# A change to a kernel

A Trainium2 kernel in raw Bass. Each change is traced through the code before it is run; then its result is given, and at the end why.

## The inputs

From the reference program:

~~~python
D_MODEL = 1024
BATCH = 1
SEQ = 2048
DEPTH = 1
MLA_HEADS = 8
MLA_Q_RANK = 256
MLA_KV_RANK = 128
MLA_NOPE_DIM = 64
MLA_ROPE_DIM = 32
MLA_QK_DIM = MLA_NOPE_DIM + MLA_ROPE_DIM
MLA_V_DIM = 64
MLA_WIDTH = MLA_HEADS * MLA_V_DIM
DSA_HEADS = 8
DSA_KV_HEADS = 2
DSA_HEAD_DIM = 64
DSA_WIDTH = DSA_HEADS * DSA_HEAD_DIM
DSA_ROT_DIM = DSA_HEAD_DIM // 4
IDX_HEADS = 8
IDX_DIM = 32
IDX_ROT_DIM = IDX_DIM // 4
INDEX_TOPK_MAX = 256
ROPE_THETA = 500000.0
Q_BLOCK = 128
NORM_EPS = 1e-6
IN_SPLITS = (
    MLA_Q_RANK, MLA_KV_RANK, MLA_ROPE_DIM, MLA_WIDTH,
    DSA_HEADS * DSA_HEAD_DIM, DSA_KV_HEADS * DSA_HEAD_DIM,
    DSA_KV_HEADS * DSA_HEAD_DIM, DSA_WIDTH,
    IDX_HEADS * IDX_DIM, IDX_DIM, IDX_HEADS,
    D_MODEL, D_MODEL,
)
D_IN = sum(IN_SPLITS)
N_MIXERS = 4
EPS = 1e-6
NEG = -1e30
BIG = 1e30
T5_BUCKETS = 32
T5_MAX_DIST = 128
ATTN_HEADS = 16
HEAD_DIM = D_MODEL // ATTN_HEADS
KV_HEADS = 4
GQA = ATTN_HEADS // KV_HEADS
SWA_WINDOW = 128
RWKV_HEAD = 64
def setup_inputs(seed=0):
    out = dict(first_inputs(seed))
    for name, value in second_inputs(seed + 1).items():
        if name != "x":
            out[name + "_2"] = value
    return out
def setup_inputs(seed=0):
    import zlib
    import numpy as np
    out = dict(_drawn_inputs(seed))
    spreads = {}
    factors = {'norm_gain': 8.0,
     'b_merge': 8.0,
     'mla_q_norm': 8.0,
     'mla_kv_norm': 8.0,
     'mla_q_gain': 8.0,
     'mla_k_gain': 8.0,
     'dsa_q_gain': 8.0,
     'dsa_k_gain': 8.0,
     'norm_g_2': 5.798,
     'a_sinks_2': 64.0}
    for name, (base, spread) in spreads.items():
        noise = np.random.default_rng([zlib.crc32(name.encode()), seed]).standard_normal(out[name].shape)
        drawn = base * np.exp(spread * noise) if base else spread * noise
        out[name] = __import__('jax').numpy.asarray(drawn.astype(out[name].dtype))
    for name, factor in factors.items():
        out[name] = (out[name] * factor).astype(out[name].dtype)
    return out
~~~

## The kernel

This version passes the check below. Parts that the changes do not touch are left out, as marked.

~~~python
import math
from contextlib import ExitStack
import numpy as np
import concourse.bass as bass
from concourse import mybir
from concourse.alu_op_type import AluOpType as ALU
F32 = mybir.dt.float32
F32R = mybir.dt.float32r
BF16 = mybir.dt.bfloat16
I32 = mybir.dt.int32
ACT = mybir.ActivationFunctionType
AX = mybir.AxisListType
P = 128
T = 2048
NT = T // P
D = 1024
KD = D // P
GT = 512
NG = T // GT
EPS = 1e-6
H = 8
QK, NOPE, ROPE_M = 96, 64, 32
HD = 64
KV = 2
IDX = 32
# ... lines 26 to 32 left out
WH, WKV, WG = 16, 4, 4
# ... lines 34 to 36 left out
class Sems:
    def __init__(self, nc):
        self.nc, self.live = nc, []
    def __call__(self, name, count=None):
        if count is None:
            self.live.append(self.nc.alloc_semaphore(name=name))
            return self.live[-1]
        return [self(f"{name}{i}") for i in range(count)]
    def end_stage(self):
# ... lines 46 to 51 stand in the diff
    return pe.matmul(out, l[0], r[0], start=False, stop=stop)
FREQS = [(ROPE_M, 0), (ROT_D, ROPE_M // 2), (ROT_I, ROPE_M // 2 + ROT_D // 2)]
# ... lines 54 to 62 left out
PARTS = [(A_COLS, 416 + IDX + H), (C_COLS, GT), (B_COLS, GT)]
# ... lines 64 to 81 left out
def stage_front(nc, sem, ident, a, h_dram, qkT, qbT, kbT, qiT, kiT, va, vb, wi, bias):
    n_slots = 12 * (NT + 2)
    uses = [("X", 0, 0), ("X", 0, 1)] + [front_turn(n) for n in range(n_slots) if front_turn(n) is not None]
    ring = {use: r for r, use in enumerate(uses)}
    place = lambda t, b: 6 * t + BLOCKS.index(b)
    S = 4
    stores_of = lambda z: 96 if BLOCKS[z % 6] == 5 else 32
    stored_until = lambda z: sum(stores_of(y) for y in range(z % S, z, S))
    with ExitStack() as c:
        sb = lambda n, s, d=F32: c.enter_context(nc.sbuf_tensor(f"b_{n}", s, d))
        wh = [sb(f"wh{x}", [P, KD, w], F32R) for x, (_, w) in enumerate(PARTS)]
        wl = [sb(f"wl{x}", [P, KD, w], F32R) for x, (_, w) in enumerate(PARTS)]
        uqs = [sb(f"uq_{n}", [P, 2, H * QK], F32R) for n in ("hi", "lo")]
        ukvs = [sb(f"ukv_{n}", [P, D], F32R) for n in ("hi", "lo")]
        xt = sb("xt", [P, 2, D])
# ... lines 97 to 102 left out
        ch = sb("ch", [P, 3, P], F32R)
# ... lines 104 to 115 left out
        gain = sb("gain", [P, KD])
# ... lines 117 to 119 left out
        ss, ms, sd, rs = (sb(n, [P, NT]) for n in ("ss", "ms", "sd", "rs"))
# ... lines 121 to 129 left out
        raw = [qk[:].rearrange("p a n -> p (a n)")[:, x * D:(x + 1) * D] for x in range(3)] + [
            sq[:, x * D:(x + 1) * D] for x in range(2)]
        slots = len(raw)
        n_w = 3 * KD // 2
        n_raw = n_w + 3
        const_in, gain_in, pos_in, freq_made, w_hi, w_lo, trig_r, trig, ident_made = (
            sem(f"b_{n}") for n in ("const_in", "gain_in", "pos_in", "freq_made", "w_hi", "w_lo", "trig_r", "trig",
                                    "ident_made"))
        bias.start(sem, c, p_u[0:WH, 2, 0:3 * P])
        w_in = sem("b_w_in", n_raw)
        x_in, h_stored = sem("b_x_in", 2), sem("b_h_stored", 2)
# ... lines 141 to 152 left out
        rows = lambda t: slice(t * P, (t + 1) * P)
# ... lines 154 to 159 left out
        def is_turned(eng, use):
            eng.wait_ge(turned, ring[use] + 1)
        def raw_of(x, k):
            return raw[(x * KD + k) // 2 % slots][:, k % 2 * GT:k % 2 * GT + PARTS[x][1]]
# ... lines 164 to 175 left out
            def load_x(t):
                if t >= 2:
                    is_turned(sp, ("X", t - 2, 1))
                sp.dma_start(xt[:, t % 2], a["x"][0][rows(t), :]).then_inc(x_in[t % 2], 16)
# ... lines 180 to 701 left out
    packed = True
# ... lines 703 to 718 left out
    steps, late = [], []
# ... lines 720 to 758 left out
    R, S = layer.depth, layer.split_ring
# ... lines 760 to 764 left out
    ring = lambda n, place: (n_b[n] + n + place) % B
    n_sub = lambda n, s: 4 * n + s
    with ExitStack() as c:
        sb = lambda n, s, d=F32: c.enter_context(nc.sbuf_tensor(f"{tag}_{n}", s, d))
# ... lines 769 to 776 left out
        spread = sb("spread", [P, 2, GT])
# ... lines 778 to 783 left out
        scored, moved, shifted, exped, turned, hi_done, lo_done, multiplied, inverted, inv_turned, spread_done, weighed, out_done = (
            sem(f"{tag}_{n}") for n in ("scored", "moved", "shifted", "exped", "turned", "hi_done",
                                        "lo_done", "multiplied", "inverted", "inv_turned", "spread_done",
                                        "weighed", "out_done"))
        stored, lowered = sem(f"{tag}_stored", 2), sem(f"{tag}_lowered")
        n_s = [sum(-(-k // GT) for u in units[:n] for k in u["keys"]) for n in range(len(units) + 1)]
        output_read = weighed if layer.packed else out_done
        layer.setup(nc, sem, ident, c, dict(exped=exped, inverted=inverted, multiplied=multiplied, moved=moved,
                                            lo_done=lo_done, n_b=n_b, n_s=n_s))
# ... lines 793 to 987 left out
    scale = QK ** -0.5
    def __init__(self, qkT, va, oT, bias_job):
        self.qkT, self.va, self.oT, self.bias_job = qkT, va, oT, bias_job
        self.of = [(h, NG - 1 - g if h % 2 else g) for h in range(H) for g in range(NG)]
        self.units = [dict(keys=[P * (NG * g + s + 1) for s in range(4)],
                           blocks=[(j, max(0, j - 4 * g)) for j in range(4 * g + 4)])
                      for _, g in self.of]
    def setup(self, nc, sem, ident, ctx, sems):
        sb = lambda n, s, d=F32: ctx.enter_context(nc.sbuf_tensor(f"mla_{n}", s, d))
# ... lines 997 to 1032 left out
        for half in range(2):
# ... lines 1034 to 1073 left out
    steps, given = [("W", 0), ("W", 1)], 0
# ... lines 1075 to 1086 left out
        before, after = tiles[n - 1] if n else None, tiles[n - 2] if n >= 2 else None
# ... lines 1088 to 1112 left out
        sb = lambda n, s, d=F32: c.enter_context(nc.sbuf_tensor(f"i_{n}", s, d))
        hT = [sb(f"hT_{n}", [P, NT, KD, P], F32R) for n in ("hi", "lo")]
        ws = sb("ws", [P, KD, P])
        wh = sb("wh", [P, 2, KD, P], F32R)
        wl = sb("wl", [P, 2, KD, P], F32R)
# ... lines 1118 to 1125 left out
        bias = sb("bias", [P, T], BF16)
# ... lines 1127 to 1147 left out
        k_in, stored, bias_in, w_loaded, w_hi, w_split, filled, evacuated = (
            sem(f"i_{n}") for n in ("k_in", "stored", "bias_in", "w_loaded", "w_hi", "w_split", "filled",
                                    "evacuated"))
        q_in, h_in, g_stored = sem("i_q_in", 2), sem("i_h_in", NG), sem("i_g_stored", 2)
        consts, scored, relued, summed, masked, started, signed, stepped, counted, turned, made, fixed = (
            sem(f"i_{n}") for n in ("consts", "scored", "relued", "summed", "masked", "started", "signed",
                                    "stepped", "counted", "turned", "made", "fixed"))
# ... lines 1155 to 1415 left out
class Dsa(Attention):
    scale = HD ** -0.5
    def __init__(self, qbT, kbT, vb, mask, oT):
        self.qbT, self.kbT, self.vb, self.mask, self.oT = qbT, kbT, vb, mask, oT
        self.units = [dict(keys=[P * (t + 1)] * 4, blocks=[(j, 0) for j in range(t + 1)])
                      for t in range(NT) for g in range(KV)]
    def setup(self, nc, sem, ident, ctx, sems):
        sb = lambda n, s, d=F32: ctx.enter_context(nc.sbuf_tensor(f"dsa_{n}", s, d))
        self.nc, self.sems = nc, sems
        self.q = sb("q", [P, 2, H, P], F32R)
        self.k_hi = sb("k_hi", [P, KV, T], F32R)
# ... lines 1427 to 1437 left out
        at = slice(t * P, (t + 1) * P)
        for half in range(2):
# ... lines 1440 to 1448 left out
        at, blocks = slice(group * GT, (group + 1) * GT), slice(4 * group, 4 * group + 4)
# ... lines 1450 to 1468 left out
    def bias(self, n, s, k0, w):
# ... lines 1470 to 1472 left out
    def store(self, n):
        t, g = n // KV, n % KV
        rows = self.oT[g * 4 * HD:(g + 1) * 4 * HD, t * P:(t + 1) * P]
# ... lines 1476 to 1486 left out
class BiasJob:
    pieces = 4
    def __init__(self, nc, ctx, one_hot, table, spread):
        self.nc, self.one_hot, self.table, self.spread = nc, one_hot, table, spread
        self.row = ctx.enter_context(nc.sbuf_tensor("t_row", [WH, 3 * P], F32))
    def start(self, sem, ctx, ps):
        sb = lambda n, s: ctx.enter_context(self.nc.sbuf_tensor(f"t_{n}", s, F32))
        self.hot, self.tab = sb("hot", [32, 3 * P]), sb("tab", [32, WH])
        self.ps = ps
        self.loaded, self.product, self.filled = (sem(f"t_{n}") for n in ("loaded", "product", "filled"))
# ... lines 1497 to 1512 left out
        self.stored = sem("t_stored")
# ... lines 1514 to 1521 left out
CHUNKS = 3
# ... lines 1523 to 1532 left out
def band_block(n):
    m, d = divmod(n, 3)
    u = m - 6
    if d == 0 or not 0 <= u < UNITS or (u < WKV and d == 1):
        return None
# ... lines 1538 to 1544 stand in the diff
        if band_block(n) is not None:
            uses.append(("B",) + band_block(n))
# ... lines 1547 to 1559 stand in the diff
        kh = sb("kh", [P, WKV, 3, P], F32R)
        kl = sb("kl", [P, WKV, 3, P], F32R)
        v = sb("v", [P, 4, WKV, P], F32R)
        probs = sb("probs", [P, 3, 4, 2 * P])
        th = sb("th", [P, 3, 4, P], F32R)
# ... lines 1565 to 1572 stand in the diff
        inv = sb("inv", [P, 3, 4])
        p_p = c.enter_context(nc.psum_tensor("win_p_p", [P, 2, GT], F32))
# ... lines 1575 to 1595 stand in the diff
            eng.wait_ge(released[ring[use] % 3], ring[use] // 3 + 1)
        def is_turned(eng, use):
            eng.wait_ge(turned, ring[use] + 1)
        @block.sync
        def _(sp):
# ... lines 1601 to 1620 stand in the diff
                    load_x(t)
                u = m - 2 * WKV
                if u >= 0:
                    t, g = divmod(u, WKV)
# ... lines 1625 to 1630 stand in the diff
        def _(pool):
            flat = spread.rearrange("h r u -> h (r u)")[:, P - 1:P - 1 + P * (3 * P - 1)]
            toeplitz = flat.rearrange("h (q u) -> q h u", u=3 * P - 1)[:, :, 0:2 * P]
            pool.dma_start(b[:], toeplitz).then_inc(bias_in, 16)
# ... lines 1635 to 1680 left out
        def _(pe):
# ... lines 1682 to 1698 left out
            def project(t, ch, part):
                use = CHUNKS * t + ch
                if part == 0:
                    if ch == 0:
                        free(pe, ("X", t, 0))
                        free(pe, ("X", t, 1))
# ... lines 1705 to 1714 stand in the diff
                t, g = divmod(u, WKV)
# ... lines 1716 to 1770 left out
        def _(act):
# ... lines 1772 to 1829 left out
            def lower_half(u):
# ... lines 1831 to 1833 left out
                nc.scalar.activation(lower[0:HD, u % 2], p_o[HD:P], ACT.Copy).then_inc(lowered, 1)
# ... lines 1835 to 1845 stand in the diff
                    use = n // 4 - 1
                    evacuate(use // CHUNKS, use % CHUNKS)
# ... lines 1848 to 1851 left out
                for use in band_turns(n):
# ... lines 1853 to 1858 stand in the diff
                use = CHUNKS * t + ch
                p = p_p[:, use % 2]
                if ch == 0:
                    dve.wait_ge(v_hi, t + 1)
# ... lines 1863 to 1892 left out
            def largest(u):
# ... lines 1894 to 1898 left out
                for x in range(4):
                    dve.wait_ge(scored, 2 * u + x // 2 + 1)
                    nc.vector.tensor_tensor_reduce(
                        out=probs[:, u % 3, x, k0:], in0=p_s[:, x // 2, x % 2, k0:], in1=b[:, 4 * g + x, k0:],
                        scale=1.0, scalar=sink8[:, 4 * g + x:4 * g + x + 1], op0=ALU.add, op1=ALU.max,
# ... lines 1904 to 1915 left out
            def join(u):
                dve.wait_ge(lowered, u + 1)
                if u >= 2:
                    dve.wait_ge(stored[u % 2], 16 * (u // 2))
                nc.vector.tensor_tensor(ot[0:HD, u % 2], p_o[0:HD], lower[0:HD, u % 2], ALU.add).then_inc(out_done, 1)
            for use in (("X", 0, 0), ("X", 0, 1)):
                turn(use)
# ... lines 1923 to 1934 stand in the diff
                    split_probs(*band_block(n - 1))
# ... lines 1936 to 1943 left out
                if d == 0 and 0 <= m - 7 < UNITS:
# ... lines 1945 to 1965 stand in the diff
        x = sb("x", [P, 2, D])
        junk = sb("junk", [P, D])
        ss, ms, sd = (sb(n, [P, NT]) for n in ("ss", "ms", "sd"))
# ... lines 1969 to 1974 stand in the diff
            sem(f"m_{n}") for n in ("w_hi", "w_lo", "gated", "o_hi", "o_lo", "branched", "weighed", "summed", "a_hi",
                                    "a_lo", "filled", "added", "squared", "meaned", "rooted"))
        block = c.enter_context(nc.Block())
        rows = lambda t: slice(t * P, (t + 1) * P)
# ... lines 1979 to 1984 stand in the diff
            return wh[:, n - KD], wl[:, n - KD]
        @block.sync
        def _(sp):
# ... lines 1988 to 2007 left out
            def load_x(t):
                if t >= 2:
                    sp.wait_ge(stored[t % 2], 16 * (t // 2))
                    sp.wait_ge(squared, t - 1)
                sp.dma_start(x[:, t % 2], residual[rows(t), :]).then_inc(x_in[t % 2], 16)
# ... lines 2013 to 2018 stand in the diff
            for n in range(1, KD):
# ... lines 2020 to 2023 left out
            for n in range(KD, 2 * KD):
# ... lines 2025 to 2030 stand in the diff
            for g in range(2, n_groups + 1):
                for n in range(4 * g, min(4 * g + 4, 4 * n_groups)):
# ... lines 2033 to 2041 stand in the diff
                sp.wait_ge(stored[p], 16 * (NT // 2))
# ... lines 2043 to 2078 left out
        def _(act):
# ... lines 2080 to 2095 left out
            def square(t):
                act.wait_ge(added, t + 1)
                if t >= 1:
                    act.wait_ge(squared, t)
                else:
                    act.wait_ge(w_lo, 2 * KD)
# ... lines 2102 to 2107 stand in the diff
                round_weights(n)
            round_a(0)
            round_o(1)
            for n in range(KD, 2 * KD):
                round_weights(n)
# ... lines 2113 to 2121 stand in the diff
            for n in range(2 * n_groups):
                pool.wait_ge(o_hi, n + 1)
                nc.gpsimd.tensor_tensor(ol[:, n % 2], o[:, n % 2], oh[:, n % 2].bitcast(F32),
                                        ALU.subtract).then_inc(o_lo, 1)
        @block.vector
        def _(dve):
# ... lines 2128 to 2151 left out
            def add(t):
                dve.wait_ge(x_in[t % 2], 16 * (t // 2 + 1))
                dve.wait_ge(filled, t + 1)
                nc.vector.tensor_tensor(x[:, t % 2], p_y[:, t % 2].rearrange("p a b -> p (a b)"), x[:, t % 2],
                                        ALU.add).then_inc(added, 1)
            def mean(t):
                dve.wait_ge(squared, t + 1)
                nc.vector.tensor_scalar(ms[:, t:t + 1], ss[:, t:t + 1], 1.0 / D, EPS, ALU.mult,
                                        ALU.add).then_inc(meaned, 1)
# ... lines 2161 to 2166 stand in the diff
                split_weights(n)
# ... lines 2168 to 2174 left out
            for g in range(1, n_groups + 1):
                if g >= 2 and g < n_groups:
                    for f in range(KD):
# ... lines 2178 to 2236 stand in the diff
                sp.dma_start(x[:, t % 2], x1[rows(t), :]).then_inc(r_in[t % 2], 16)
# ... lines 2238 to 2262 stand in the diff
            load_r(0)
# ... lines 2264 to 2274 left out
        def _(pe):
            def open_group(g):
                pe.wait_ge(h_in[g % 2], 32 * (g // 2 + 1))
                for b in range(BANKS):
# ... lines 2279 to 2286 stand in the diff
                    last.then_inc(z_made, 1)
            def multiply(t):
                g, s = t // 2, slice(t % 2 * P, (t % 2 + 1) * P)
                if t >= 2:
                    pe.wait_ge(added, t - 1)
# ... lines 2292 to 2308 left out
        def _(act):
# ... lines 2310 to 2316 left out
            def round_a(g):
                if g >= 1:
                    act.wait_ge(filled, 2 * g)
                for b in range(BANKS):
                    act.wait_ge(gated, BANKS * g + b + 1)
                    nc.scalar.activation(ah[:, 2 * b:2 * b + 2], a[:, 2 * b:2 * b + 2], ACT.Copy).then_inc(a_hi, 1)
            def square(t):
                act.wait_ge(added, t + 1)
                if t >= 1:
                    act.wait_ge(squared, t)
# ... lines 2327 to 2344 stand in the diff
                square(2 * g - 1)
                round_a(g)
                if g + 1 < n_groups:
# ... lines 2348 to 2360 left out
        def _(dve):
# ... lines 2362 to 2366 left out
            def add(t):
# ... lines 2368 to 2372 left out
                nc.vector.tensor_scalar(ms[:, t:t + 1], ss[:, t:t + 1], 1.0 / D, EPS, ALU.mult,
                                        ALU.add).then_inc(meaned, 1)
            def finish(t):
                dve.wait_ge(rooted, t + 1)
                nc.vector.reciprocal(fs[:, t:t + 1], sd[:, t:t + 1])
# ... lines 2378 to 2398 stand in the diff
                    finish(t)
# ... lines 2400 to 2403 left out
def program(nc, a, out):
    with ExitStack() as c:
        sem = Sems(nc)
        dram = lambda n, *s, d=F32: nc.dram_tensor(f"scratch_{n}", s, d).ap()
        gates = dram("gates", 3072, T)
# ... lines 2409 to 2413 left out
        oaT, obT = dram("oaT", H * HD, T), dram("obT", H * HD, T)
        x1 = dram("x1", T, D)
        h2T, o2T = dram("h2T", 2, P, KD, T), dram("o2T", WH * HD, T)
        spread = dram("spread", WH, P, 3 * P)
        ident = c.enter_context(nc.sbuf_tensor("ident", [P, P], F32))
        rs = c.enter_context(nc.sbuf_tensor("rs_2", [P, NT], F32))
        with ExitStack() as c1:
            bias = BiasJob(nc, c1, a["one_hot"], a["t5_table_2"], spread)
            stage_front(nc, sem, ident, a, h_dram, qkT, qbT, kbT, qiT, kiT, va, vb, wi, bias)
            sem.end_stage()
            stage_attention(nc, sem, "mla", ident, Mla(qkT, va, oaT, bias))
            sem.end_stage()
        stage_index(nc, sem, ident, qiT, kiT, wi, mask, h_dram, a["w_in"][0],
                    a["b_merge"][0].rearrange("a n -> (a n)"), gates)
# ... lines 2428 to 2440 stand in the diff
    w = given["w_in"][0]
    packed = np.zeros((3, KD, P, GT), w.dtype)
    for part, (columns, _) in enumerate(PARTS):
# ... lines 2444 to 2450 stand in the diff
    w = np.stack([w_mla, w_dsa]).reshape(2, 4, P, KD, P)
    return np.ascontiguousarray(w.transpose(3, 2, 0, 1, 4).reshape(KD, P, D))
_INS = ["x", "positions", "norm_gain", "w_in", "b_merge", "mla_q_norm", "mla_w_uq", "mla_kv_norm",
# ... lines 2454 to 2456 left out
def kernel(**inputs):
# ... lines 2458 to 2460 left out
    given = {name: np.ascontiguousarray(inputs[name]) for name in _INS}
# ... lines 2462 to 2472 left out
~~~

## The check

Each version is built for the chip and then run in the instruction-level simulator with its race detector on. The run must end, and the outputs must be finite and agree with the reference within bounds. A version can fail by a data race, a semaphore race, a deadlock, NaN or inf, wrong values, a read of memory that it has not written, or a refusal by the build. The simulator fills memory that was never written with NaN and refuses most reads of bytes that still belong to an earlier tile.

## Change 1, to the kernel above

~~~diff
--- before.py
+++ after.py
@@ -46,6 +46,16 @@
         self.nc.clear_and_free_semaphores(self.live)
         self.nc.all_engine_barrier()
         self.live = []
+class Space:
+    def __init__(self, nc, *ranges):
+        self.nc, self.ranges = nc, [list(r) for r in ranges]
+    def __call__(self, name, shape, dtype=F32):
+        size = -(-math.prod(shape[1:]) * (2 if dtype == BF16 else 4) // 32) * 32
+        for r in self.ranges:
+            if r[1] - r[0] >= size:
+                r[0] += size
+                return self.nc.alloc_sbuf_tensor_at(name, shape, dtype, offset=r[0] - size)
+        raise ValueError(f"no room for {name}")
 def mm3(pe, out, l, r, start, stop):
     pe.matmul(out, l[0], r[1], start=start, stop=False)
     pe.matmul(out, l[1], r[0], start=False, stop=False)
@@ -1538,7 +1548,27 @@
     return u, d - 1
 def block_index(u, j):
     return u if u < WKV else WKV + 2 * (u - WKV) + j
-def stage_banded(nc, sem, ident, x1, rs, gain_dram, w_in, spread, sinks, hT, oT):
+class FinalInputs:
+    def __init__(self, nc, at, band, w_z, hT, oT):
+        self.w_z, self.hT, self.oT, self.gain = w_z, hT, oT, band.gain
+        self.zh, self.zl = (nc.alloc_sbuf_tensor_at(f"f_z{half}", [P, KD, D], F32R, offset=at + 2 * BAND_W * x)
+                            for x, half in enumerate("hl"))
+        self.hs = nc.alloc_sbuf_tensor_at("f_hs", [P, 2, 2, KD, 2 * P], F32R, offset=at + 4 * BAND_W)
+        self.x = nc.alloc_sbuf_tensor_at("f_x", [P, 2, D], F32, offset=at + 6 * BAND_W)
+        self.a = nc.alloc_sbuf_tensor_at("f_a", [P, KD, 2 * P], F32, offset=at + 6 * BAND_W + 8192)
+        self.z_in = [nc.alloc_semaphore(name=f"f_z_in{k}") for k in range(KD)]
+        self.h_in = [nc.alloc_semaphore(name=f"f_h_in{x}") for x in range(2)]
+        self.a_in = nc.alloc_semaphore(name="f_a_in")
+    def load_z(self, sp, k):
+        sp.dma_start(self.x[:, k % 2], self.w_z[k * P:(k + 1) * P, :]).then_inc(self.z_in[k], 16)
+    def load_h(self, sp, g):
+        for half in range(2):
+            sp.dma_start(self.hs[:, g % 2, half].bitcast(F32), self.hT[half, :, :, g * 2 * P:(g + 1) * 2 * P])\
+                .then_inc(self.h_in[g % 2], 16)
+    def load_a(self, sp, g):
+        sp.dma_start(self.a[:], self.oT.rearrange("(k p) t -> p k t", p=P)[:, :, g * 2 * P:(g + 1) * 2 * P])\
+            .then_inc(self.a_in, 16)
+def stage_banded(nc, sem, ident, x1, rs, band, spread, hT, oT, at, final):
     n_slots = 3 * (UNITS + 7)
     uses = [("X", 0, 0), ("X", 0, 1)]
     for n in range(n_slots):
@@ -1547,13 +1577,13 @@
         uses += band_turns(n)
     ring = {use: r for r, use in enumerate(uses)}
     with ExitStack() as c:
-        sb = lambda n, s, d=F32: c.enter_context(nc.sbuf_tensor(f"win_{n}", s, d))
-        wh = sb("wh", [P, CHUNKS, KD, GT], F32R)
-        wl = sb("wl", [P, CHUNKS, KD, GT], F32R)
-        b = sb("bias", [P, WH, 2 * P])
-        xt = sb("xt", [P, 2, D])
+        space = Space(nc, (at + 6 * BAND_W + 8192, nc.sbuf_usable_end))
+        sb = lambda n, s, d=F32: space(f"win_{n}", s, d)
+        wh, wl, xt, gain, sink, x_in, const_in = (band.wh, band.wl, band.xt, band.gain, band.sink, band.x_in,
+                                                  band.const_in)
         xh = sb("xh", [P, 2, KD, P], F32R)
         xl = sb("xl", [P, 2, KD, P], F32R)
+        b = sb("bias", [P, WH, 2 * P])
         kd = sb("kd", [P, WKV, 2, HD])
         qs = sb("qs", [P, 2, KD, P], F32R)
         qT = sb("qT", [P, WH, P], F32R)
@@ -1565,8 +1595,6 @@
         tl = sb("tl", [P, 3, 4, P], F32R)
         ot = sb("ot", [P, 2, GT])
         lower = sb("lower", [P, 2, GT])
-        gain = sb("gain", [P, KD])
-        sink = sb("sink", [P, WH])
         sink8 = sb("sink8", [P, WH])
         maxes, shift, sink_arg, e_sink, sums, total = (
             sb(n, [P, 3, 4]) for n in ("maxes", "shift", "sink_arg", "e_sink", "sums", "total"))
@@ -1575,21 +1603,22 @@
         p_t = c.enter_context(nc.psum_tensor("win_p_t", [P, 3, GT], F32))
         p_s = c.enter_context(nc.psum_tensor("win_p_s", [P, 2, 2, 2 * P], F32))
         p_o = c.enter_context(nc.psum_tensor("win_p_o", [P, GT], F32))
-        w_in_done = sem("win_w_in", CHUNKS * KD // 2)
-        x_in, x_stored, stored = (sem(f"win_{n}", 2) for n in ("x_in", "x_stored", "stored"))
+        w_in_done = sem("win_w_in", KD // 2)
+        x_stored, stored = (sem(f"win_{n}", 2) for n in ("x_stored", "stored"))
+        z_hi, z_lo = sem("win_z_hi"), sem("win_z_lo")
         released = sem("win_released", 3)
-        (const_in, bias_in, w_hi, w_split, x_hi, projected, k_dup, v_hi, q_hi, evacuated, turned, k_hi,
+        (bias_in, w_hi, w_split, x_hi, projected, k_dup, v_hi, q_hi, evacuated, turned, k_hi,
          scored, moved, shifted, sink_shifted, exped, p_hi, multiplied, summed, inverted, x_normed, normed, lowered,
          out_done) = (
             sem(f"win_{n}") for n in
-            ("const_in", "bias_in", "w_hi", "w_split", "x_hi", "projected", "k_dup", "v_hi", "q_hi",
+            ("bias_in", "w_hi", "w_split", "x_hi", "projected", "k_dup", "v_hi", "q_hi",
              "evacuated", "turned", "k_hi", "scored", "moved", "shifted", "sink_shifted", "exped", "p_hi",
              "multiplied", "summed", "inverted", "x_normed", "normed", "lowered", "out_done"))
         block = c.enter_context(nc.Block())
-        columns = [WH * HD, 0, GT]
+        last_slot, late = 12 * NT + 2, CHUNKS - 1
         raw = [probs[:, x].rearrange("p h k -> p (h k)") for x in range(3)] + [
             x[:].rearrange("p a n -> p (a n)") for x in (ot, lower)]
-        raw_of = lambda ch, k: raw[(ch * KD + k) // 2 % 5][:, k % 2 * GT:(k % 2 + 1) * GT]
+        raw_of = lambda k: raw[k // 2][:, k % 2 * GT:(k % 2 + 1) * GT]
         tile_of = lambda u: u // WKV
         first_key = lambda u: P if tile_of(u) == 0 else 0
         def free(eng, use):
@@ -1601,20 +1630,10 @@
             def load_x(t):
                 if t >= 2:
                     is_turned(sp, ("X", t - 2, 1))
-                sp.dma_start(xt[:, t % 2], x1[t * P:(t + 1) * P, :]).then_inc(x_in[t % 2], 16)
-            load_x(0)
-            sp.dma_start(gain[:], gain_dram.rearrange("(k p) -> p k", p=P),
-                         allow_slow_non_contiguous=True).then_inc(const_in, 16)
-            sp.dma_start(sink[:], sinks.partition_broadcast(P)).then_inc(const_in, 16)
-            view = w_in.rearrange("(k p) n -> p k n", p=P)
-            for ch in range(CHUNKS):
-                for k in range(0, KD, 2):
-                    n = (ch * KD + k) // 2
-                    if n >= 5:
-                        sp.wait_ge(w_split, 2 * (n - 5) + 2)
-                    sp.dma_start(raw[n % 5].rearrange("p (k n) -> p k n", k=2),
-                                 view[:, k:k + 2, columns[ch]:columns[ch] + GT]).then_inc(w_in_done[n], 16)
-            load_x(1)
+                band.load_x(sp, t)
+            for n in range(KD // 2):
+                sp.dma_start(raw[n], band.w_qkv[late * KD // 2 + n]).then_inc(w_in_done[n], 16)
+            z_after = {52: (0, 1), 58: (2,), 59: (3, 4), 60: (5,), 61: (6, 7)}
             for m in range(2 * WKV + UNITS):
                 t = m // WKV + 2
                 if m % WKV == 0 and t < NT:
@@ -1625,6 +1644,20 @@
                     sp.wait_ge(out_done, u + 1)
                     sp.dma_start(oT[g * 4 * HD:(g + 1) * 4 * HD, t * P:(t + 1) * P].rearrange("(h d) t -> d h t", d=HD),
                                  ot[0:HD, u % 2].rearrange("p (h t) -> p h t", t=P)).then_inc(stored[u % 2], 16)
+                for k in z_after.get(u, ()):
+                    if k < 2:
+                        is_turned(sp, ("X", NT - 1, 1))
+                    else:
+                        sp.wait_ge(z_lo, k - 1)
+                    final.load_z(sp, k)
+                if u == 58:
+                    sp.wait_ge(projected, CHUNKS * NT)
+                    for p in range(2):
+                        sp.wait_ge(x_stored[p], 32 * NT // 2)
+                        sp.wait_ge(stored[p], 64)
+                    final.load_h(sp, 0)
+                    final.load_a(sp, 0)
+                    final.load_h(sp, 1)
             for p in range(2):
                 sp.wait_ge(stored[p], 16 * UNITS // 2)
         @block.gpsimd
@@ -1705,10 +1738,10 @@
                     if use >= 2:
                         pe.wait_ge(evacuated, use - 1)
                 for k in (2 * part, 2 * part + 1):
-                    if t == 0:
-                        pe.wait_ge(w_split, ch * KD + k + 1)
+                    if t == 0 and ch == late:
+                        pe.wait_ge(w_split, k + 1)
                     last = mm3(nc.tensor, p_p[:, use % 2], (xh[:, t % 2, k], xl[:, t % 2, k]),
-                               (wh[:, ch, k], wl[:, ch, k]), start=k == 0, stop=k == KD - 1)
+                               (wh[ch][:, k], wl[ch][:, k]), start=k == 0, stop=k == KD - 1)
                 if part == 3:
                     last.then_inc(projected, 1)
             def score(u):
@@ -1835,11 +1868,15 @@
             turn(("X", 0, 0))
             turn(("X", 0, 1))
             act.wait_ge(const_in, 32)
-            for ch in range(CHUNKS):
-                for k in range(KD):
-                    act.wait_ge(w_in_done[(ch * KD + k) // 2], 16)
-                    nc.scalar.activation(wh[:, ch, k], raw_of(ch, k), ACT.Copy,
-                                         scale=gain[:, k:k + 1]).then_inc(w_hi, 1)
+            def round_z(k):
+                if k == 0:
+                    act.wait_ge(projected, CHUNKS * NT)
+                act.wait_ge(final.z_in[k], 16)
+                nc.scalar.activation(final.zh[:, k], final.x[:, k % 2], ACT.Copy,
+                                     scale=gain[:, k:k + 1]).then_inc(z_hi, 1)
+            for k in range(KD):
+                act.wait_ge(w_in_done[k // 2], 16)
+                nc.scalar.activation(wh[late][:, k], raw_of(k), ACT.Copy, scale=gain[:, k:k + 1]).then_inc(w_hi, 1)
             for n in range(n_slots):
                 m, d = divmod(n, 3)
                 if n and n % 4 == 0 and n <= 12 * NT:
@@ -1853,6 +1890,8 @@
                     turn(use)
                 if d and 0 <= m - 4 < UNITS:
                     exponentials(m - 4, d - 1)
+                if n >= last_slot and (n - last_slot) % 2 == 0 and (n - last_slot) // 2 < KD:
+                    round_z((n - last_slot) // 2)
         @block.vector
         def _(dve):
             def evacuate(t, ch):
@@ -1923,12 +1962,16 @@
             dve.wait_ge(const_in, 32)
             nc.vector.tensor_scalar(sink8[:], sink[:], 1 / BAND_SCALE, None, ALU.mult)
             dve.drain()
-            for ch in range(CHUNKS):
-                for k in range(KD):
-                    dve.wait_ge(w_hi, ch * KD + k + 1)
-                    nc.vector.scalar_tensor_tensor(out=wl[:, ch, k], in0=raw_of(ch, k),
-                                                   scalar=gain[:, k:k + 1], in1=wh[:, ch, k].bitcast(F32),
-                                                   op0=ALU.mult, op1=ALU.subtract).then_inc(w_split, 1)
+            def split_z(k):
+                dve.wait_ge(z_hi, k + 1)
+                nc.vector.scalar_tensor_tensor(out=final.zl[:, k], in0=final.x[:, k % 2], scalar=gain[:, k:k + 1],
+                                               in1=final.zh[:, k].bitcast(F32), op0=ALU.mult,
+                                               op1=ALU.subtract).then_inc(z_lo, 1)
+            for k in range(KD):
+                dve.wait_ge(w_hi, k + 1)
+                nc.vector.scalar_tensor_tensor(out=wl[late][:, k], in0=raw_of(k), scalar=gain[:, k:k + 1],
+                                               in1=wh[late][:, k].bitcast(F32), op0=ALU.mult,
+                                               op1=ALU.subtract).then_inc(w_split, 1)
             for n in range(n_slots + 1):
                 m, d = divmod(n, 3)
                 if n and band_block(n - 1) is not None:
@@ -1945,21 +1988,41 @@
                     join(m - 7)
                 if d == 1 and 0 <= m - 5 < UNITS:
                     invert(m - 5)
-def stage_merge(nc, sem, oaT, obT, gates, w_branch, w_out, residual, out, rs):
+                if n > last_slot and (n - last_slot) % 2 == 1 and (n - last_slot) // 2 < KD:
+                    split_z((n - last_slot) // 2)
+BAND_W = 16384
+class BandInputs:
+    def __init__(self, nc, ctx, at, x1, gain, sinks, w_qkv):
+        self.x1, self.gain_dram, self.sinks, self.w_qkv = x1, gain, sinks, w_qkv
+        self.gain = ctx.enter_context(nc.sbuf_tensor("win_gain", [P, KD], F32))
+        self.sink = ctx.enter_context(nc.sbuf_tensor("win_sink", [P, WH], F32))
+        self.wh, self.wl = ([nc.alloc_sbuf_tensor_at(f"win_w{half}{ch}", [P, KD, GT], F32R,
+                                                     offset=at + BAND_W * (2 * ch + x)) for ch in range(CHUNKS)]
+                            for x, half in enumerate("hl"))
+        self.xt = nc.alloc_sbuf_tensor_at("win_xt", [P, 2, D], F32, offset=at + 2 * CHUNKS * BAND_W)
+        self.const_in = nc.alloc_semaphore(name="win_const_in")
+        self.x_in = [nc.alloc_semaphore(name=f"win_x_in{x}") for x in range(2)]
+    def load_consts(self, sp):
+        sp.dma_start(self.gain[:], self.gain_dram).then_inc(self.const_in, 16)
+        sp.dma_start(self.sink[:], self.sinks.partition_broadcast(P)).then_inc(self.const_in, 16)
+    def load_x(self, sp, t):
+        sp.dma_start(self.xt[:, t % 2], self.x1[t * P:(t + 1) * P, :]).then_inc(self.x_in[t % 2], 16)
+def stage_merge(nc, sem, oaT, obT, gates, w_branch, w_out, residual, out, rs, at, band):
     GO = 2 * P
     n_groups = T // GO
     KO = 4
     with ExitStack() as c:
-        sb = lambda n, s, d=F32: c.enter_context(nc.sbuf_tensor(f"m_{n}", s, d))
+        space = Space(nc, (at, nc.sbuf_usable_end))
+        sb = lambda n, s, d=F32: space(f"m_{n}", s, d)
         bh = sb("bh", [P, KD, 2, KO, P], F32R)
         bl = sb("bl", [P, KD, 2, KO, P], F32R)
-        wh = sb("wh", [P, KD, D], F32R)
-        wl = sb("wl", [P, KD, D], F32R)
         o = sb("o", [P, 2, KO, GO])
         gate = sb("gate", [P, 2, KO, GO])
         oh = sb("oh", [P, 2, KO, GO], F32R)
         ol = sb("ol", [P, 2, KO, GO], F32R)
         m = sb("m", [P, 2, 2, 2, GO])
+        wh = sb("wh", [P, KD, D], F32R)
+        wl = sb("wl", [P, KD, D], F32R)
         merged = sb("merged", [P, KD, GO])
         ah = sb("ah", [P, KD, GO], F32R)
         al = sb("al", [P, KD, GO], F32R)
@@ -1969,6 +2032,8 @@
         p_b = c.enter_context(nc.psum_tensor("m_p_b", [P, 4, 2, GO], F32))
         p_y = c.enter_context(nc.psum_tensor("m_p_y", [P, 2, 2, GT], F32))
         w_in = sem("m_w_in", 2 * KD)
+        n_band = 2 * KD // 2
+        band_in, band_hi, band_lo = sem("m_band_in", n_band), sem("m_band_hi"), sem("m_band_lo")
         o_in, m_in, x_in, stored = (sem(f"m_{n}", 2) for n in ("o_in", "m_in", "x_in", "stored"))
         (w_hi, w_lo, gated, o_hi, o_lo, branched, weighed, summed, a_hi, a_lo, filled, added, squared, meaned,
          rooted) = (
@@ -1979,6 +2044,8 @@
         tok = lambda g: slice(g * GO, (g + 1) * GO)
         raw = [x[:, 0], x[:, 1], junk[:]]
         slots = len(raw)
+        band_raw = [y.rearrange("p k t -> p (k t)") for y in (o[:, 0], o[:, 1], gate[:, 0], gate[:, 1])]
+        band_part = lambda n: band_raw[n // 2 % 4][:, n % 2 * GT:(n % 2 + 1) * GT]
         def halves_of(n):
             if n < KD:
                 return tuple(y[:, n].rearrange("p x k f -> p (x k f)") for y in (bh, bl))
@@ -2013,6 +2080,8 @@
             def store(t):
                 sp.wait_ge(added, t + 1)
                 sp.dma_start(out[rows(t), :], x[:, t % 2]).then_inc(stored[t % 2], 16)
+            def load_band(n):
+                sp.dma_start(band_raw[n % 4], band.w_qkv[n]).then_inc(band_in[n], 16)
             load_w(0)
             load_o(0)
             load_m(0)
@@ -2025,6 +2094,7 @@
                 load_w(n)
                 if n < KD + 6:
                     load_m(n - KD + 2)
+            band.load_consts(sp)
             sp.wait_ge(w_lo, 2 * KD)
             load_x(0)
             load_x(1)
@@ -2033,9 +2103,20 @@
                     if n % 4 == 0:
                         load_o(g)
                     load_m(n)
+                if g == n_groups:
+                    sp.wait_ge(o_lo, 2 * n_groups)
+                    for n in range(4):
+                        load_band(n)
                 for t in (2 * g - 4, 2 * g - 3):
                     store(t)
+                    if t == NT - 3:
+                        for n in range(4, n_band):
+                            sp.wait_ge(band_lo, 2 * (n - 4) + 2)
+                            load_band(n)
                     load_x(t + 2)
+            sp.wait_ge(summed, KD * n_groups)
+            band.load_x(sp, 0)
+            band.load_x(sp, 1)
             store(NT - 2)
             store(NT - 1)
             for p in range(2):
@@ -2102,6 +2183,15 @@
                 nc.scalar.activation(junk[:], x[:, t % 2], ACT.Square, accum_out=ss[:, t:t + 1]).then_inc(squared, 1)
                 act.wait_ge(meaned, t + 1)
                 nc.scalar.activation(sd[:, t:t + 1], ms[:, t:t + 1], ACT.Sqrt).then_inc(rooted, 1)
+            def round_band(ch):
+                if ch == 0:
+                    act.wait_ge(band.const_in, 32)
+                    act.wait_ge(branched, KD * n_groups)
+                for k in range(KD):
+                    n = KD * ch + k
+                    act.wait_ge(band_in[n // 2], 16)
+                    nc.scalar.activation(band.wh[ch][:, k], band_part(n), ACT.Copy,
+                                         scale=band.gain[:, k:k + 1]).then_inc(band_hi, 1)
             round_weights(0)
             round_o(0)
             for n in range(1, KD):
@@ -2113,9 +2203,13 @@
             for g in range(1, n_groups + 1):
                 if g + 1 < n_groups:
                     round_o(g + 1)
+                if g == n_groups - 1:
+                    round_band(0)
                 square(2 * g - 2)
                 if g < n_groups:
                     round_a(g)
+                if g == n_groups - 1:
+                    round_band(1)
                 square(2 * g - 1)
         @block.gpsimd
         def _(pool):
@@ -2161,6 +2255,13 @@
             def invert(t):
                 dve.wait_ge(rooted, t + 1)
                 nc.vector.reciprocal(rs[:, t:t + 1], sd[:, t:t + 1])
+            def split_band(ch):
+                for k in range(KD):
+                    n = KD * ch + k
+                    dve.wait_ge(band_hi, n + 1)
+                    nc.vector.scalar_tensor_tensor(out=band.wl[ch][:, k], in0=band_part(n),
+                                                   scalar=band.gain[:, k:k + 1], in1=band.wh[ch][:, k].bitcast(F32),
+                                                   op0=ALU.mult, op1=ALU.subtract).then_inc(band_lo, 1)
             split_weights(0)
             gate_group(0)
             for n in range(1, KD):
@@ -2178,59 +2279,56 @@
                         weigh(g, f)
                 if g + 1 < n_groups:
                     gate_group(g + 1)
+                if g == n_groups - 1:
+                    split_band(0)
                 add(2 * g - 2)
                 mean(2 * g - 2)
                 add(2 * g - 1)
                 if g < n_groups:
                     split_a(g)
+                if g == n_groups - 1:
+                    split_band(1)
                 invert(2 * g - 2)
                 mean(2 * g - 1)
                 invert(2 * g - 1)
-def stage_final(nc, sem, hT, oT, x1, gain_dram, w_z, w_out, final_gain, out):
+def stage_final(nc, sem, given, x1, w_out, final_gain, out, at):
     GO = 2 * P
     n_groups = T // GO
     BANKS = KD // 2
     with ExitStack() as c:
-        sb = lambda n, s, d=F32: c.enter_context(nc.sbuf_tensor(f"f_{n}", s, d))
-        zh = sb("zh", [P, KD, D], F32R)
-        zl = sb("zl", [P, KD, D], F32R)
+        space = Space(nc, (at + 6 * BAND_W + 16384, nc.sbuf_usable_end))
+        sb = lambda n, s, d=F32: space(f"f_{n}", s, d)
+        zh, zl, hs, a, x, h_in, a_in = given.zh, given.zl, given.hs, given.a, given.x, given.h_in, given.a_in
         oh = sb("oh", [P, KD, D], F32R)
         ol = sb("ol", [P, KD, D], F32R)
-        hs = sb("hs", [P, 2, 2, KD, GO], F32R)
-        a = sb("a", [P, KD, GO])
         z = sb("z", [P, 2, 2, GO])
         ah = sb("ah", [P, KD, GO], F32R)
         al = sb("al", [P, KD, GO], F32R)
-        x = sb("x", [P, 2, D])
-        gain = sb("gain", [P, KD])
         f_gain = sb("f_gain", [P, D])
         junk = sb("junk", [P, D], BF16)
         ss, ms, sd, fs = (sb(n, [P, NT]) for n in ("ss", "ms", "sd", "fs"))
         p_z = c.enter_context(nc.psum_tensor("f_p_z", [P, BANKS, 2, GO], F32))
         p_y = c.enter_context(nc.psum_tensor("f_p_y", [P, 2, 2, GT], F32))
-        z_in, w_in = sem("f_z_in", KD), sem("f_w_in", KD)
-        h_in, r_in, stored = (sem(f"f_{n}", 2) for n in ("h_in", "r_in", "stored"))
-        (const_in, a_in, z_hi, z_lo, w_hi, w_lo, z_made, opened, gated, a_hi, a_lo, filled, added, squared, meaned,
+        w_in = sem("f_w_in", KD)
+        r_in, stored = (sem(f"f_{n}", 2) for n in ("r_in", "stored"))
+        (const_in, w_hi, w_lo, z_made, opened, gated, a_hi, a_lo, filled, added, squared, meaned,
          rooted, done) = (
-            sem(f"f_{n}") for n in ("const_in", "a_in", "z_hi", "z_lo", "w_hi", "w_lo", "z_made", "opened", "gated",
+            sem(f"f_{n}") for n in ("const_in", "w_hi", "w_lo", "z_made", "opened", "gated",
                                     "a_hi", "a_lo", "filled", "added", "squared", "meaned", "rooted", "done"))
         block = c.enter_context(nc.Block())
         rows = lambda t: slice(t * P, (t + 1) * P)
         raw = [x[:, 0], x[:, 1], f_gain[:]]
         slots = len(raw)
-        by_column = lambda n: raw[n % slots].rearrange("p (k n) -> p k n", n=P)
         @block.sync
         def _(sp):
             def load_h(g):
                 if g >= 2:
                     sp.wait_ge(z_made, BANKS * (g - 1))
-                for half in range(2):
-                    sp.dma_start(hs[:, g % 2, half].bitcast(F32), hT[half, :, :, g * GO:(g + 1) * GO])\
-                        .then_inc(h_in[g % 2], 16)
+                given.load_h(sp, g)
             def load_a(g):
                 if g >= 1:
                     sp.wait_ge(a_lo, BANKS * g)
-                sp.dma_start(a[:], oT.rearrange("(k p) t -> p k t", p=P)[:, :, g * GO:(g + 1) * GO]).then_inc(a_in, 16)
+                given.load_a(sp, g)
             def load_r(t):
                 if t >= 2:
                     sp.wait_ge(stored[t % 2], 16 * (t // 2))
@@ -2238,25 +2336,10 @@
             def store(t):
                 sp.wait_ge(done, t + 1)
                 sp.dma_start(out[rows(t), :], x[:, t % 2]).then_inc(stored[t % 2], 16)
-            sp.dma_start(gain[:], gain_dram.rearrange("(k p) -> p k", p=P),
-                         allow_slow_non_contiguous=True).then_inc(const_in, 16)
-            view = w_z.rearrange("(k p) n -> p k n", p=P)
-            for n in range(KD):
-                if n >= slots:
-                    sp.wait_ge(z_lo, n - slots + 1)
-                sp.dma_start(by_column(n), view[:, :, n * P:(n + 1) * P]).then_inc(z_in[n], 16)
-                if n == 0:
-                    load_h(0)
-                if n == 3:
-                    load_a(0)
-                    load_h(1)
             for k in range(KD):
-                n = KD + k
-                if n - slots < KD:
-                    sp.wait_ge(z_lo, n - slots + 1)
-                else:
+                if k >= slots:
                     sp.wait_ge(w_lo, k - slots + 1)
-                sp.dma_start(raw[n % slots], w_out[rows(k), :]).then_inc(w_in[k], 16)
+                sp.dma_start(raw[k % slots], w_out[rows(k), :]).then_inc(w_in[k], 16)
             load_a(1)
             sp.wait_ge(w_lo, KD)
             sp.dma_start(f_gain[:], final_gain.partition_broadcast(P)).then_inc(const_in, 16)
@@ -2279,8 +2362,6 @@
                     if g >= 1:
                         pe.wait_ge(opened, BANKS * (g - 1) + b + 1)
                     for f in (2 * b, 2 * b + 1):
-                        if g == 0:
-                            pe.wait_ge(z_lo, f + 1)
                         for k in range(KD):
                             last = mm3(nc.tensor, p_z[:, b, f % 2], [w[:, k, f * P:(f + 1) * P] for w in (zh, zl)],
                                        (hs[:, g % 2, 0, k], hs[:, g % 2, 1, k]), start=k == 0, stop=k == KD - 1)
@@ -2327,18 +2408,11 @@
                 nc.scalar.activation(junk[:], x[:, t % 2], ACT.Square, accum_out=ss[:, t:t + 1]).then_inc(squared, 1)
                 act.wait_ge(meaned, t + 1)
                 nc.scalar.activation(sd[:, t:t + 1], ms[:, t:t + 1], ACT.Sqrt).then_inc(rooted, 1)
-            act.wait_ge(const_in, 16)
-            for n in range(KD):
-                act.wait_ge(z_in[n], 16)
-                for k in range(KD):
-                    last = nc.scalar.activation(zh[:, k, n * P:(n + 1) * P], by_column(n)[:, k], ACT.Copy,
-                                                scale=gain[:, k:k + 1])
-                last.then_inc(z_hi, 1)
             silu(0)
             round_a(0)
             for k in range(KD):
                 act.wait_ge(w_in[k], 16)
-                nc.scalar.activation(oh[:, k], raw[(KD + k) % slots], ACT.Copy).then_inc(w_hi, 1)
+                nc.scalar.activation(oh[:, k], raw[k % slots], ACT.Copy).then_inc(w_hi, 1)
             silu(1)
             for g in range(1, n_groups):
                 square(2 * g - 2)
@@ -2378,21 +2452,12 @@
                 dve.drain()
                 nc.vector.scalar_tensor_tensor(out=x[:, t % 2], in0=x[:, t % 2], scalar=fs[:, t:t + 1],
                                                in1=f_gain[:], op0=ALU.mult, op1=ALU.mult).then_inc(done, 1)
-            dve.wait_ge(const_in, 16)
-            for n in range(KD):
-                dve.wait_ge(z_hi, n + 1)
-                for k in range(KD):
-                    s = slice(n * P, (n + 1) * P)
-                    last = nc.vector.scalar_tensor_tensor(out=zl[:, k, s], in0=by_column(n)[:, k],
-                                                          scalar=gain[:, k:k + 1], in1=zh[:, k, s].bitcast(F32),
-                                                          op0=ALU.mult, op1=ALU.subtract)
-                last.then_inc(z_lo, 1)
             split_a(0)
             for k in range(KD):
                 dve.wait_ge(w_hi, k + 1)
-                nc.vector.tensor_tensor(ol[:, k], raw[(KD + k) % slots], oh[:, k].bitcast(F32),
+                nc.vector.tensor_tensor(ol[:, k], raw[k % slots], oh[:, k].bitcast(F32),
                                         ALU.subtract).then_inc(w_lo, 1)
-            dve.wait_ge(const_in, 32)
+            dve.wait_ge(const_in, 16)
             for g in range(1, n_groups):
                 for t in (2 * g - 2, 2 * g - 1):
                     add(t)
@@ -2428,13 +2493,17 @@
         sem.end_stage()
         stage_attention(nc, sem, "dsa", ident, Dsa(qbT, kbT, vb, mask, obT))
         sem.end_stage()
-        stage_merge(nc, sem, oaT, obT, gates, a["w_branch_p"], a["w_out"][0], a["x"][0], x1, rs)
+        w_in, qkv = a["a_w_in_2"][0], (WH + 2 * WKV) * HD
+        band_space = c.enter_context(ExitStack())
+        band = BandInputs(nc, band_space, -(-(nc.sbuf_base + 128) // 64) * 64, x1, a["norm_g_2_p"], a["a_sinks_2"][0],
+                          a["w_qkv_p"])
+        at = -(-nc.sbuf_base // 64) * 64
+        final = FinalInputs(nc, at, band, w_in[:, qkv:qkv + D], h2T, o2T)
+        stage_merge(nc, sem, oaT, obT, gates, a["w_branch_p"], a["w_out"][0], a["x"][0], x1, rs, at, band)
         sem.end_stage()
-        w_in, qkv = a["a_w_in_2"][0], (WH + 2 * WKV) * HD
-        stage_banded(nc, sem, ident, x1, rs, a["norm_g_2"][0], w_in, spread, a["a_sinks_2"][0], h2T, o2T)
+        stage_banded(nc, sem, ident, x1, rs, band, spread, h2T, o2T, at, final)
         sem.end_stage()
-        stage_final(nc, sem, h2T, o2T, x1, a["norm_g_2"][0], w_in[:, qkv:qkv + D], a["a_w_out_2"][0],
-                    a["final_g_2"], out[0])
+        stage_final(nc, sem, final, x1, a["a_w_out_2"][0], a["final_g_2"], out[0], at)
         sem.end_stage()
 def front_layouts(given):
     by_part = lambda x, n: np.ascontiguousarray(x.reshape(n, P).T)
@@ -2444,7 +2513,10 @@
         for c0, n, at in columns:
             packed[part, :, :, at:at + n] = w[:, c0:c0 + n].reshape(KD, P, n)
     packed = packed.reshape(3 * KD // 2, 2, P, GT).transpose(0, 2, 1, 3).reshape(3 * KD // 2, P, 2 * GT)
-    return {"w_front_p": np.ascontiguousarray(packed), "norm_gain_p": by_part(given["norm_gain"], KD),
+    columns = [(WH * HD, GT), (0, GT), (GT, GT)]
+    qkv = np.stack([given["a_w_in_2"][0][:, c0:c0 + n] for c0, n in columns]).reshape(CHUNKS * KD // 2, 2, P, GT)
+    qkv = np.ascontiguousarray(qkv.transpose(0, 2, 1, 3).reshape(CHUNKS * KD // 2, P, 2 * GT))
+    return {"w_qkv_p": qkv, "norm_g_2_p": by_part(given["norm_g_2"], KD), "w_front_p": np.ascontiguousarray(packed), "norm_gain_p": by_part(given["norm_gain"], KD),
             "c_gain_p": by_part(np.concatenate([given["mla_q_norm"][0], given["mla_kv_norm"][0]]), 3),
             "positions_p": by_part(given["positions"], NT)}
 def branch_layout(w_mla, w_dsa):
~~~

### Trace

**Step 1. Hunks in order.**
- `Space`: a bump allocator over raw SBUF ranges, rounding to 32 bytes.
- `FinalInputs`: `f_zh`, `f_zl`, `f_hs`, `f_x`, `f_a` at fixed offsets, with semaphores outside `Sems.live`.
- `stage_banded` set-up: weights, `xt`, `gain`, `sink`, `x_in`, `const_in` come from `band`; only chunk 2 is loaded here; `z_hi`, `z_lo` are new.
- Banded SP: `z_after` loads, plus `load_h`/`load_a` at u=58. PE waits `w_split` only for `late`. ACT gains `round_z`, DVE `split_z`.
- `BandInputs`: chunks at `at + 16384*(2ch+x)`, `xt` at +98304.
- `stage_merge`: reordered tensors, `load_band`, `round_band`, `split_band`, early `band.load_x`.
- `stage_final`: z weights, first h and first a arrive loaded; `const_in` falls to 16; raw slots are renumbered.
- `program` and `front_layouts`: offsets, `w_qkv_p`, `norm_g_2_p`.

**Step 2. Map, KiB relative to `at`.** Merge: bh 0-32, bl 32-64, o 64-72, gate 72-80, oh 80-88, ol 88-96, m 96-104, wh 104-136, wl 136-168, merged/ah/al 168-192, x 192-200, junk 200-204. Band: wh0/wl0 0-32, wh1/wl1 32-64, wh2/wl2 64-96, xt 96-104. Final: zh 0-32, zl 32-64, hs 64-96, x 96-104, a 104-112. So xt lies on m, `f_x` on xt, and `f_a` on banded `xh` (104-112).

**Step 3. Are the two origins equal?** The band origin is round64(base+128). `at` is round64 of the base after gain (32 B) and sink (64 B), so round64(base+96). For base a multiple of 64 both give base+128. For base at 32 mod 64 they differ by 64 bytes, and xt slot 1 would spill into merge `wh`. ident (512) and rs (64) keep a 64-aligned start aligned. The initial base is not printed, so this stays a residual risk.

**Step 4. Space in banded.** From +106496: xh 8192, xl 8192, b 16384, kd 2048, qs 8192, qT 8192, kh 6144, kl 6144, v 8192, probs 12288, th 6144, tl 6144, ot 4096, lower 4096 make 104448. sink8 and seven 48-byte tensors padded to 64 add 512. The end is at+211456. With a zero start `at` is 704, giving 212160 against about 212,800. The old stage held 98304+8192+104960+96 = 211552 above base 576, or 212128, and it fitted; the growth is 32 bytes. Merge ends near 204 KiB and final near 202 KiB.

**Step 5. Merge: may band chunk 0 overwrite bh?** `act.wait_ge(branched, KD * n_groups)` asks for 64; `p_b` holds four f banks, so one increment per f fits, though that line is left out. ACT reaches it at g=7. PE needs DVE `weigh(7, f)`, which stands before `split_band(0)` at g=7, and the `load_m` of 28..31 precedes SP's stores there. DVE writes wl0 only after `band_hi`. Closed.

**Step 6. Merge: staging.** SP at g=8 waits `o_lo` 16, then loads o[:,0], o[:,1], gate[:,0], gate[:,1], each 4096 bytes. `o_lo` follows `o_hi`, which follows gating, so o and gate are both read out. SP gets to g=8 after `load_x(13)`, which needs squared 12 from square(11), ACT at g=6. ACT then blocks at g=7 in `round_band(0)` for band_in 0..3, which SP can serve. No cycle.
Second batch: SP store(12) needs added 13 (DVE after `split_band(0)`), load_x(14) needs squared 13, store(13) needs added 14 (after mean(12)). Loads n=4..7 wait `band_lo` 2, 4, 6, 8, all from chunk 0, so each reused buffer has been read by both engines. `round_band(1)` then runs, and square(13) follows. `load_x(15)` needs squared 14 and is placed after the band loads, so it blocks nothing that it needs. DVE takes split_a(7), fed by round_a(7), before `split_band(1)`. The order is consistent.

**Step 7. Early xt load.** It overwrites m after `summed` 64. Its source x1 rows 0..255 were stored by store(0) and store(1); load_x(2) and load_x(3) waited stored[0] and stored[1] at 16 with one store in flight each. The Trainium skill's DMA page makes the full completion count the proof of landing, and it is held here. `x_in` is not in `live`, so `end_stage` does not clear it; banded then continues at t=2.

**Step 8. Banded start.** Raw n=0..3 takes `w_qkv[8+n]`: probs 0..2 and ot, 4096 bytes each. Chunk order K/V (1024), 0, 512 agrees with the old `columns`. `reshape(12,2,P,GT).transpose(0,2,1,3)` puts k rows 2j, 2j+1 side by side, as `raw_of` reads them. PE waits `w_split` k+1 for ch 2; chunks 0 and 1 were finished before the stage barrier. `by_part` gives gain[p,k]=g[kP+p], the former view.

**Step 9. Banded tail, by slots.** `last_slot`=194, n_slots=213. ACT rounds z k at n=194+2k (last 208); DVE splits at 195+2k (last 209), inside both loops. join(u) runs at n=3(u+7).
- u=52 (n=177): SP waits X(15,1) turned, which must precede project(15,0) at n=180. join(54) at 183 needs only store 52, already issued. Both xt slots are then dead.
- u=58 (n=195): z 2 needs z_lo 1, given at n=195. ACT's round_z(0) waited projected 48, and the last project ends by slot 191.
- u=59 (198): z 3, 4 need z_lo 2, 3, given by n=199. u=60 (201): z 5 needs 4, given at 201 after join(60). u=61 (204): z 6, 7 need 5, 6, given at 203 and 205. round_z(6) at 206 finds its load issued.
- join(62) at 207 needs store 60, issued before that visit's z wait. No cycle.

**Step 10. Overwrites in the tail.** zh/zl cover chunks 0 and 1: ACT waits projected 48, DVE waits z_hi. hs covers chunk 2: SP waits projected 48. `f_a` covers xh: projected 48 ends PE reads, x_stored 256 (32 per tile, eight tiles per parity) ends the hT stores; the store lines are left out. load_a(0) reads oT tiles 0, 1, units 0..7, four per parity, hence 64; join waits for the store two units back, so one store per parity is in flight and 64 means those four. hT is fully stored before load_h.

**Step 11. Final.** w_out k goes to raw[k%3] and waits w_lo k-2 from k=3; ACT and DVE index alike. f_gain is loaded after w_lo 8. `const_in` has one increment, and DVE waits 16. h_in counts start at 32 and a_in at 16 from banded, as the old loads left them. Writes by row k of zh give the same layout as the old column blocks. The operands of these writes are all SBUF at partition 0.

**Step 12. Weighing.** No ordering fault appears. The riskiest access is `load_a(0)` over xh, closed by `sp.wait_ge(x_stored[p], 32 * NT // 2)` with `projected`. What remains is the 64-byte origin question, the hidden counts of `branched`, `summed` and `x_stored`, and the thin space margin. The forecast is a pass.

Verdict before the run: it passes the check (chance of passing: 80 in 100).

### Result

The version passed the check. It also gave the right result on a Trainium2 chip.

## Why change 1 passed

A near version failed with a data race:

~~~text
RaceCondition: Single-core race (core 0)
WRITE(f_a_28957) without proper synchronization with prior op READ(win_xh_32762) that updates win_x_stored0 to 240, but this WRITE only waited on win_x_stored0 >= 224 since its last clear or decrement (416 increments before that are not counted). Both are SDMA packets (numbered per (queue, engine) ring, over the whole run, in the order their producers registered them): prior is packets on SWDGE queue 0 (qPoolDynamic) engines 0,1,2,3,4,5,6,7,8,9,10,11,12,13,14,15 (#139 on engine 0); current is packets on HWDGE queue of SP (qSPDynamicHW) engines 0,1,2,3,4,5,6,7,8,9,10,11,12,13,14,15 (#886 on eng [cut]
[cut]
~~~

From that version to this one:

~~~diff
--- before.py
+++ after.py
@@ -1654,5 +1654,5 @@
                     sp.wait_ge(projected, CHUNKS * NT)
                     for p in range(2):
-                        sp.wait_ge(x_stored[p], 64)
+                        sp.wait_ge(x_stored[p], 32 * NT // 2)
                         sp.wait_ge(stored[p], 64)
                     final.load_h(sp, 0)
~~~

The tightest place is `final.load_a(sp, 0)` at u=58. `f_a` sits at `at + 6 * BAND_W + 8192`, the offset of the first tensor that the banded `space` hands out, `xh`. PE reads of `xh` end with `sp.wait_ge(projected, CHUNKS * NT)`, 48. That does not cover all the DMAs that copy `xh` out for `hT`: those of tiles 14 and 15 stay open. The DMAs that copy `xh` out raise `x_stored[p]` by 32 per tile, two increments of 16, so eight tiles per parity give 256, and `32 * NT // 2` is 256.

The near version waited for 64, two tiles per parity: enough for tokens 0 to 511 of `h2T`, which `load_h(0)` and `load_h(1)` read, but not for releasing `xh`. The message names the pair: the write of `f_a` against a read of `win_xh` that raises `win_x_stored0` to 240. That is 224 + 16, so it belongs to tile 14, the last even tile. The 224 that SP did know likely came through the wait before tile 14 overwrote its `xh` slot; that line is left out.

The deciding rule comes from the code and the message: a DMA on another queue may write an overlay only after the DMA reads of the old tensor complete. The skill page on DMA agrees: only the full completion count proves that a DMA has finished, and transfers on different queues are not ordered. The near version was not run on a chip.

The trace in hindsight. Step 10 decided it: it put `f_a` over `xh`, counted 32 per tile and eight tiles to 256, and kept the DMA reads apart from PE's. The near version's message confirms that pair. Recounted: banded ends at +211456, final's offsets add to 202 KiB, z splits run at 195 to 209. Step 5 (`branched`), step 7 (`summed`) and step 10 (the `x_stored` lines) rested on left-out lines. The pass settles the space margin of step 4 and shows that those waits can be met without a reported race. The message fixes increments of 16 on `win_x_stored0`. Step 3's possible 64-byte difference between the two origins showed in no reported fault; the base itself stays unprinted.

To carry over. When a prefetch for the next stage is laid over a live tensor, list every reader of the old bytes, outgoing DMAs included, and check that the wait counts their last completion; a count that covers only the data being fetched does not free the destination.
